# Division of the weight hi/lo split between GpSimd and VectorE, with the ring-slot waits that follow from it

A Trainium2 kernel in raw Bass, reviewed for correctness before it was run.

## The reference

~~~python
import jax
import jax.numpy as jnp
from jax import lax
import numpy as np
D_MODEL = 1024
BATCH = 1
SEQ = 256
DEPTH = 1
D_MIX = 2 * D_MODEL
EPS = 1e-6
NEG_INF = -1e30
ATT_WIDTH = D_MIX // 4
ATT_HEAD_DIM = 64
ATT_HEADS = ATT_WIDTH // ATT_HEAD_DIM
MOBA_BLOCK = 256
MOBA_TOPK = 3
MOBA_Q_CHUNK = 32
SSM_WIDTH = D_MIX // 2
SSM_HEAD_DIM = 64
SSM_HEADS = SSM_WIDTH // SSM_HEAD_DIM
SSM_GROUPS = 2
SSM_STATE = 128
SSM_CONV = 4
SSM_CHUNK = 128
SSM_CONV_DIM = SSM_WIDTH + 2 * SSM_GROUPS * SSM_STATE
MLSTM_WIDTH = D_MIX // 4
MLSTM_HEAD_DIM = 128
MLSTM_HEADS = MLSTM_WIDTH // MLSTM_HEAD_DIM
MLSTM_CONV = 4
MLSTM_CHUNK = 128
FFN_HIDDEN = 11 * D_MODEL // 4
FFN_CONV = 3
PROJ_SIZES = (ATT_WIDTH, ATT_WIDTH, ATT_WIDTH,
              SSM_WIDTH, SSM_CONV_DIM, SSM_HEADS,
              2 * MLSTM_WIDTH, MLSTM_WIDTH, MLSTM_WIDTH,
              MLSTM_HEADS, MLSTM_HEADS)
P_IN = sum(PROJ_SIZES)
kernel_name = "hybrid_moba_ssd_mlstm_convglu"
def rmsnorm(x, w):
    xf = x.astype(jnp.float32)
    y = xf * lax.rsqrt(jnp.mean(xf * xf, axis=-1, keepdims=True) + EPS)
    return (y * w.astype(jnp.float32)).astype(x.dtype)
def causal_dwconv(x, w, b):
    k_width, chans = w.shape
    y = lax.conv_general_dilated(x, w[:, None, :].astype(x.dtype), window_strides=(1,),
                                 padding=[(k_width - 1, 0)],
                                 dimension_numbers=('NWC', 'WIO', 'NWC'),
                                 feature_group_count=chans)
    return y + b.astype(x.dtype)
def split_columns(t, sizes):
    offs = np.cumsum(np.array(sizes))[:-1]
    return jnp.split(t, [int(o) for o in offs], axis=-1)
def moba_attention(q, k, v):
    bsz, seq, heads, dh = q.shape
    n_blocks = -(-seq // MOBA_BLOCK)
    n_gate = max(n_blocks, MOBA_TOPK)
    pad = n_blocks * MOBA_BLOCK - seq
    q = q.transpose(0, 2, 1, 3)
    k = jnp.pad(k.transpose(0, 2, 1, 3), ((0, 0), (0, 0), (0, pad), (0, 0)))
    v = jnp.pad(v.transpose(0, 2, 1, 3), ((0, 0), (0, 0), (0, pad), (0, 0)))
    k_blocks = k.reshape(bsz, heads, n_blocks, MOBA_BLOCK, dh)
    v_blocks = v.reshape(bsz, heads, n_blocks, MOBA_BLOCK, dh)
    k_mean = jnp.mean(k_blocks.astype(jnp.float32), axis=3)
    k_mean = jnp.pad(k_mean, ((0, 0), (0, 0), (0, n_gate - n_blocks), (0, 0)))
    n_chunks = seq // MOBA_Q_CHUNK
    q_chunks = jnp.moveaxis(q.reshape(bsz, heads, n_chunks, MOBA_Q_CHUNK, dh), 2, 0)
    b_idx = jnp.arange(bsz)[:, None, None, None]
    h_idx = jnp.arange(heads)[None, :, None, None]
    slot = jnp.arange(MOBA_TOPK + 1)
    is_routed = slot < MOBA_TOPK
    key_off = jnp.arange(MOBA_BLOCK)
    block_ids = jnp.arange(n_gate)
    scale = dh ** -0.5
    def attend_chunk(args):
        qc, c = args
        start = c * MOBA_Q_CHUNK
        own = start // MOBA_BLOCK
        q_pos = start + jnp.arange(MOBA_Q_CHUNK)
        gate = jnp.einsum('bhqd,bhnd->bhqn', qc.astype(jnp.float32), k_mean)
        gate = jnp.where(block_ids < own, gate, NEG_INF)
        _, top_idx = lax.top_k(gate, MOBA_TOPK)
        top_idx = jnp.minimum(top_idx, n_blocks - 1)
        own_idx = jnp.full(top_idx.shape[:-1] + (1,), own, dtype=top_idx.dtype)
        sel = jnp.concatenate([top_idx, own_idx], axis=-1)
        k_sel = k_blocks[b_idx, h_idx, sel]
        v_sel = v_blocks[b_idx, h_idx, sel]
        s = jnp.einsum('bhqd,bhqrkd->bhqrk', qc, k_sel,
                       preferred_element_type=jnp.float32) * scale
        causal = (own * MOBA_BLOCK + key_off)[None, :] <= q_pos[:, None]
        valid = jnp.where(is_routed[None, :, None], (slot < own)[None, :, None],
                          causal[:, None, :])
        p = jax.nn.softmax(jnp.where(valid, s, NEG_INF), axis=(-2, -1))
        return jnp.einsum('bhqrk,bhqrkd->bhqd', p.astype(v_sel.dtype), v_sel)
    out = lax.map(attend_chunk, (q_chunks, jnp.arange(n_chunks)))
    return out.transpose(1, 0, 3, 2, 4).reshape(bsz, seq, heads * dh)
def mamba2_ssd(z, xbc, dt_raw, conv_w, conv_b, dt_bias, a_log, d_skip, norm_w):
    bsz, seq, _ = z.shape
    hpg = SSM_HEADS // SSM_GROUPS
    n_chunks = seq // SSM_CHUNK
    xbc = jax.nn.silu(causal_dwconv(xbc, conv_w, conv_b)).astype(jnp.float32)
    xs, b_in, c_in = jnp.split(xbc, [SSM_WIDTH, SSM_WIDTH + SSM_GROUPS * SSM_STATE], axis=-1)
    xs = xs.reshape(bsz, n_chunks, SSM_CHUNK, SSM_GROUPS, hpg, SSM_HEAD_DIM)
    b_in = b_in.reshape(bsz, n_chunks, SSM_CHUNK, SSM_GROUPS, SSM_STATE)
    c_in = c_in.reshape(bsz, n_chunks, SSM_CHUNK, SSM_GROUPS, SSM_STATE)
    dt = jax.nn.softplus(dt_raw.astype(jnp.float32) + dt_bias.astype(jnp.float32))
    dt = dt.reshape(bsz, n_chunks, SSM_CHUNK, SSM_GROUPS, hpg)
    a = -jnp.exp(a_log.astype(jnp.float32)).reshape(SSM_GROUPS, hpg)
    log_decay = jnp.cumsum(dt * a, axis=2)
    x_dt = xs * dt[..., None]
    causal = jnp.tril(jnp.ones((SSM_CHUNK, SSM_CHUNK), dtype=bool))[:, :, None, None]
    seg = log_decay[:, :, :, None] - log_decay[:, :, None, :]
    decay = jnp.exp(jnp.where(causal, seg, -jnp.inf))
    cb = jnp.einsum('bclgn,bcsgn->bclsg', c_in, b_in)
    y = jnp.einsum('bclsg,bclsge,bcsgep->bclgep', cb, decay, x_dt)
    to_end = jnp.exp(log_decay[:, :, -1:] - log_decay)
    chunk_states = jnp.einsum('bclgn,bclge,bclgep->bcgepn', b_in, to_end, x_dt)
    chunk_decay = jnp.exp(log_decay[:, :, -1])
    def carry_state(state, inp):
        s_chunk, d_chunk = inp
        return state * d_chunk[..., None, None] + s_chunk, state
    init = jnp.zeros((bsz, SSM_GROUPS, hpg, SSM_HEAD_DIM, SSM_STATE), jnp.float32)
    _, start = lax.scan(carry_state, init,
                        (jnp.moveaxis(chunk_states, 1, 0), jnp.moveaxis(chunk_decay, 1, 0)))
    start = jnp.moveaxis(start, 0, 1)
    y = y + jnp.einsum('bclgn,bcgepn,bclge->bclgep', c_in, start, jnp.exp(log_decay))
    y = y + xs * d_skip.astype(jnp.float32).reshape(SSM_GROUPS, hpg)[:, :, None]
    y = y.reshape(bsz, seq, SSM_WIDTH) * jax.nn.silu(z.astype(jnp.float32))
    y = rmsnorm(y.reshape(bsz, seq, SSM_GROUPS, SSM_WIDTH // SSM_GROUPS),
                norm_w.reshape(SSM_GROUPS, SSM_WIDTH // SSM_GROUPS))
    return y.reshape(bsz, seq, SSM_WIDTH).astype(z.dtype)
def mlstm_chunkwise(qk_pre, v, o_pre, i_pre, f_pre, conv_w, conv_b, i_bias, f_bias, norm_w):
    out_dtype = o_pre.dtype
    bsz, seq, _ = v.shape
    n_chunks = seq // MLSTM_CHUNK
    shp = (bsz, n_chunks, MLSTM_CHUNK, MLSTM_HEADS, MLSTM_HEAD_DIM)
    gshp = shp[:-1]
    qk = jax.nn.silu(causal_dwconv(qk_pre, conv_w, conv_b)).astype(jnp.float32)
    q, k = jnp.split(qk, 2, axis=-1)
    q = q.reshape(shp)
    k = k.reshape(shp) * (MLSTM_HEAD_DIM ** -0.5)
    v = v.astype(jnp.float32).reshape(shp)
    log_i = (i_pre.astype(jnp.float32) + i_bias.astype(jnp.float32)).reshape(gshp)
    log_f = jax.nn.log_sigmoid(f_pre.astype(jnp.float32) + f_bias.astype(jnp.float32)).reshape(gshp)
    cum_f = jnp.cumsum(log_f, axis=2)
    tot_f = cum_f[:, :, -1]
    a = tot_f[:, :, None] - cum_f + log_i
    m_loc = jnp.max(a, axis=2)
    w_loc = jnp.exp(a - m_loc[:, :, None])
    c_loc = jnp.einsum('bclh,bclhd,bclhe->bchde', w_loc, v, k)
    n_loc = jnp.einsum('bclh,bclhe->bche', w_loc, k)
    def carry_state(carry, inp):
        c_st, n_st, m_st = carry
        cl, nl, ml, gc = inp
        m_new = jnp.maximum(gc + m_st, ml)
        s_old = jnp.exp(gc + m_st - m_new)
        s_new = jnp.exp(ml - m_new)
        new = (c_st * s_old[..., None, None] + cl * s_new[..., None, None],
               n_st * s_old[..., None] + nl * s_new[..., None],
               m_new)
        return new, carry
    init = (jnp.zeros((bsz, MLSTM_HEADS, MLSTM_HEAD_DIM, MLSTM_HEAD_DIM), jnp.float32),
            jnp.zeros((bsz, MLSTM_HEADS, MLSTM_HEAD_DIM), jnp.float32),
            jnp.zeros((bsz, MLSTM_HEADS), jnp.float32))
    _, (c_start, n_start, m_start) = lax.scan(
        carry_state, init,
        (jnp.moveaxis(c_loc, 1, 0), jnp.moveaxis(n_loc, 1, 0),
         jnp.moveaxis(m_loc, 1, 0), jnp.moveaxis(tot_f, 1, 0)))
    c_start = jnp.moveaxis(c_start, 0, 1)
    n_start = jnp.moveaxis(n_start, 0, 1)
    m_start = jnp.moveaxis(m_start, 0, 1)
    causal = jnp.tril(jnp.ones((MLSTM_CHUNK, MLSTM_CHUNK), dtype=bool))[:, :, None]
    d = cum_f[:, :, :, None] - cum_f[:, :, None, :] + log_i[:, :, None, :]
    d = jnp.where(causal, d, -jnp.inf)
    inter = cum_f + m_start[:, :, None]
    m_row = jnp.maximum(jnp.max(d, axis=3), inter)
    w_intra = jnp.exp(d - m_row[:, :, :, None])
    w_inter = jnp.exp(inter - m_row)
    scores = jnp.einsum('bcthd,bcshd->bctsh', q, k) * w_intra
    num = (jnp.einsum('bctsh,bcshd->bcthd', scores, v)
           + w_inter[..., None] * jnp.einsum('bchde,bcthe->bcthd', c_start, q))
    den = jnp.sum(scores, axis=3) + w_inter * jnp.einsum('bche,bcthe->bcth', n_start, q)
    h = num / jnp.maximum(jnp.abs(den), jnp.exp(-m_row))[..., None]
    h = rmsnorm(h, norm_w.reshape(MLSTM_HEADS, MLSTM_HEAD_DIM))
    h = jax.nn.sigmoid(o_pre.astype(jnp.float32)).reshape(shp) * h
    return h.reshape(bsz, seq, MLSTM_WIDTH).astype(out_dtype)
def conv_glu(h, w_up, conv_w, conv_b, w_down):
    gate, val = jnp.split(jnp.einsum('bsd,df->bsf', h, w_up), 2, axis=-1)
    gate = causal_dwconv(gate, conv_w, conv_b)
    return jnp.einsum('bsf,fd->bsd', jax.nn.gelu(gate, approximate=False) * val, w_down)
def setup_inputs(seed: int = 0) -> dict:
    key = jax.random.key(seed)
    ks = jax.random.split(key, 24)
    f32 = jnp.float32
    def nrm(k, shape, scale):
        return jax.random.normal(k, shape, f32) * scale
    def gain(k, shape):
        return 1.0 + 0.02 * jax.random.normal(k, shape, f32)
    dt0 = jnp.exp(jax.random.uniform(ks[7], (DEPTH, SSM_HEADS), f32,
                                     minval=float(np.log(1e-3)), maxval=float(np.log(1e-1))))
    return {
        "x": jax.random.normal(ks[0], (BATCH, SEQ, D_MODEL), f32),
        "norm1_w": gain(ks[1], (DEPTH, D_MODEL)),
        "w_in": nrm(ks[2], (DEPTH, D_MODEL, P_IN), D_MODEL ** -0.5),
        "q_norm_w": gain(ks[3], (DEPTH, ATT_HEAD_DIM)),
        "k_norm_w": gain(ks[4], (DEPTH, ATT_HEAD_DIM)),
        "ssm_conv_w": nrm(ks[5], (DEPTH, SSM_CONV, SSM_CONV_DIM), SSM_CONV ** -0.5),
        "ssm_conv_b": nrm(ks[6], (DEPTH, SSM_CONV_DIM), 0.02),
        "ssm_dt_bias": dt0 + jnp.log(-jnp.expm1(-dt0)),
        "ssm_a_log": jnp.log(jax.random.uniform(ks[8], (DEPTH, SSM_HEADS), f32, minval=1.0, maxval=16.0)),
        "ssm_d": gain(ks[9], (DEPTH, SSM_HEADS)),
        "ssm_norm_w": gain(ks[10], (DEPTH, SSM_WIDTH)),
        "mlstm_conv_w": nrm(ks[11], (DEPTH, MLSTM_CONV, 2 * MLSTM_WIDTH), MLSTM_CONV ** -0.5),
        "mlstm_conv_b": nrm(ks[12], (DEPTH, 2 * MLSTM_WIDTH), 0.02),
        "mlstm_i_bias": nrm(ks[13], (DEPTH, MLSTM_HEADS), 0.1),
        "mlstm_f_bias": jnp.linspace(3.0, 6.0, MLSTM_HEADS, dtype=f32)[None, :]
                        + nrm(ks[14], (DEPTH, MLSTM_HEADS), 0.02),
        "mlstm_norm_w": gain(ks[15], (DEPTH, MLSTM_WIDTH)),
        "w_out": nrm(ks[16], (DEPTH, D_MIX, D_MODEL), D_MIX ** -0.5),
        "norm2_w": gain(ks[17], (DEPTH, D_MODEL)),
        "ffn_w_up": nrm(ks[18], (DEPTH, D_MODEL, 2 * FFN_HIDDEN), D_MODEL ** -0.5),
        "ffn_conv_w": nrm(ks[19], (DEPTH, FFN_CONV, FFN_HIDDEN), FFN_CONV ** -0.5),
        "ffn_conv_b": nrm(ks[20], (DEPTH, FFN_HIDDEN), 0.02),
        "ffn_w_down": nrm(ks[21], (DEPTH, FFN_HIDDEN, D_MODEL), FFN_HIDDEN ** -0.5),
    }
def reference(x, norm1_w, w_in, q_norm_w, k_norm_w, ssm_conv_w, ssm_conv_b, ssm_dt_bias,
              ssm_a_log, ssm_d, ssm_norm_w, mlstm_conv_w, mlstm_conv_b, mlstm_i_bias,
              mlstm_f_bias, mlstm_norm_w, w_out, norm2_w, ffn_w_up, ffn_conv_w, ffn_conv_b,
              ffn_w_down):
    bsz, seq, _ = x.shape
    for l in range(DEPTH):
        h = rmsnorm(x, norm1_w[l])
        proj = jnp.einsum('bsd,dp->bsp', h, w_in[l])
        (aq, ak, av, z, xbc, dt_raw, m_qk, m_v, m_o, m_i, m_f) = split_columns(proj, PROJ_SIZES)
        head_shape = (bsz, seq, ATT_HEADS, ATT_HEAD_DIM)
        aq = rmsnorm(aq.reshape(head_shape), q_norm_w[l])
        ak = rmsnorm(ak.reshape(head_shape), k_norm_w[l])
        y_att = moba_attention(aq, ak, av.reshape(head_shape))
        y_ssm = mamba2_ssd(z, xbc, dt_raw, ssm_conv_w[l], ssm_conv_b[l], ssm_dt_bias[l],
                           ssm_a_log[l], ssm_d[l], ssm_norm_w[l])
        y_mlstm = mlstm_chunkwise(m_qk, m_v, m_o, m_i, m_f, mlstm_conv_w[l], mlstm_conv_b[l],
                                  mlstm_i_bias[l], mlstm_f_bias[l], mlstm_norm_w[l])
        mix = jnp.concatenate([y_att, y_ssm, y_mlstm], axis=-1)
        x = x + jnp.einsum('bsm,md->bsd', mix, w_out[l])
        h = rmsnorm(x, norm2_w[l])
        x = x + conv_glu(h, ffn_w_up[l], ffn_conv_w[l], ffn_conv_b[l], ffn_w_down[l])
    return x
_drawn_inputs = setup_inputs
def setup_inputs(seed=0):
    import zlib
    import numpy as np
    out = dict(_drawn_inputs(seed))
    spreads = {}
    factors = {'q_norm_w': 8.0,
     'k_norm_w': 8.0,
     'ssm_conv_b': 2.985,
     'ssm_d': 5.652,
     'ssm_norm_w': 4.766,
     'mlstm_conv_b': 8.0,
     'mlstm_i_bias': 8.0,
     'mlstm_norm_w': 8.0,
     'norm2_w': 4.333,
     'ffn_conv_b': 6.151}
    for name, (base, spread) in spreads.items():
        noise = np.random.default_rng([zlib.crc32(name.encode()), seed]).standard_normal(out[name].shape)
        drawn = base * np.exp(spread * noise) if base else spread * noise
        out[name] = jnp.asarray(drawn.astype(out[name].dtype))
    for name, factor in factors.items():
        out[name] = (out[name] * factor).astype(out[name].dtype)
    return out
~~~

## The kernel before

This version passed the check below.

Parts that the change does not touch are left out, as marked.

~~~python
from contextlib import ExitStack
import concourse.bass as bass
from concourse import mybir
F32 = mybir.dt.float32
F32R = mybir.dt.float32r
ACT = mybir.ActivationFunctionType
ALU = mybir.AluOpType
AX = mybir.AxisListType
P = 128
EPS = 1e-6
NEG = -1e30
def build(nc, A, out):
    _, T, D = A["x"].shape
    NT = T // P
    KD = D // P
    AW, DH = D // 2, 64
    AH = AW // DH
    SW = D
    SH, NG = SW // 64, 2
    MW = D // 2
    MH = MW // P
    FH = A["ffn_w_down"].shape[1]
    FC = FH // P
    FJ = FC // 2
    GC = 512
    SCALE_A = DH ** -0.5
    SCALE_M = float(P) ** -0.5
    VA = 132
    assert (T, D, SH, AH, MH) == (256, 1024, 16, 8, 4) and FC % 2 == 0 and FJ % 2 == 1
    o_z = 3 * AW
    o_xbc = o_z + SW
    o_dt = o_xbc + SW + 2 * NG * P
    o_mqk = o_dt + SH
    o_mv = o_mqk + 2 * MW
    o_mo = o_mv + MW
    o_if = o_mo + MW
    w_in, w_out = A["w_in"][0], A["w_out"][0]
    w_up, w_down = A["ffn_w_up"][0], A["ffn_w_down"][0]
    GROUPS = [o_xbc, o_xbc + GC, o_xbc + 2 * GC, o_mqk, o_mqk + GC, o_mv, 0, AW, o_mo, 2 * AW, o_z, o_z + GC]
    NCONV = 5
    G_MV, G_AQ, G_AK, G_MO, G_AV, G_Z = 5, 6, 7, 8, 9, 10
    OUT_PAIRS = [0, 12, 14, 2, 4, 6, 8, 10]
    U_OUT = 2 * len(GROUPS)
    U_FFN = U_OUT + len(OUT_PAIRS)
    POOL_UNITS = (4, 6, 8, 10, 12)
    NR = 3
    with ExitStack() as ctx:
        def sb(name, shape, dt=F32):
            return ctx.enter_context(nc.sbuf_tensor(name, shape, dt))
        def sem(name):
            return ctx.enter_context(nc.semaphore(name))
        x_sb = sb("x_sb", [P, NT, D])
        wraw = sb("wraw", [P, NR, 2048])
        whi = sb("whi", [P, NR, 2048], F32R)
        wlo = sb("wlo", [P, NR, 2048], F32R)
        hT_hi = sb("hT_hi", [P, KD, T], F32R)
        hT_lo = sb("hT_lo", [P, KD, T], F32R)
        mixT_hi = sb("mixT_hi", [P, 8, T], F32R)
        mixT_lo = sb("mixT_lo", [P, 8, T], F32R)
        xn = sb("xn", [P, NT, D])
        stat = sb("stat", [P, 40])
        par = sb("par", [P, P + 4 * FC + 2])
        ident = sb("ident", [P, P])
        cmask = sb("cmask", [P, 384])
        ones = sb("ones", [16, P])
        one_hot = sb("one_hot", [16, 16], F32R)
        bias3 = sb("bias3", [P, 4])
        expa = sb("expa", [16, 1])
        Dbc = sb("Dbc", [P, SH])
        ld = sb("ld", [16, T])
        ld_hi = sb("ld_hi", [16, T], F32R)
        ld_lo = sb("ld_lo", [16, T], F32R)
        mrow_hi = sb("mrow_hi", [4, T], F32R)
        mrow_lo = sb("mrow_lo", [4, T], F32R)
        mrow = sb("mrow", [4, T])
        mstart = sb("mstart", [4, 1])
        cols = sb("cols", [P, 6 * 16 + 5 * 4])
        sums = sb("sums", [P, AH, 8])
        sums2 = sb("sums2", [P, 2, NT * AH])
        vaug = sb("vaug", [P, NT, MH, VA])
        mqkT = sb("mqkT", [P, 8, T])
        acc = sb("acc", [P, 2, 2, T])
        junk = acc[:, :, :, :].rearrange("p a b t -> p (a b t)")
        xbcT = sb("xbcT", [P, 12, T])
        qkT = xbcT
        v_att = xbcT[:, 8:12, :].rearrange("p c t -> p (c t)").rearrange("p (c n) -> p c n", c=NT)
        so_b = sb("so_b", [P, 1024])
        so = so_b[:, :].rearrange("p (c n) -> p c n", c=NT)
        seg_b = sb("seg_b", [P, 2048])
        seg = seg_b[:, :].rearrange("p (a c h l) -> p a c h l", a=2, c=NT, h=4)
        prow1, prow2 = seg_b[:, 0:P], seg_b[0:4 * FC + 2, P:2 * P]
        w24 = seg_b[:, 2 * P:2 * P + KD * 68].rearrange("p (k n) -> p k n", k=KD)
        pr = seg_b[:, 0:5 * 384].rearrange("p (a n) -> p a n", a=5)
        xdt_b = sb("xdt_b", [P, 2048])
        xdt = xdt_b[:, :].rearrange("p (c n) -> p c n", c=NT)
        pT = xdt_b[:, 0:4 * 384].rearrange("p (a n) -> p a n", a=4)
        r_u, r_e, r_v, r_l = (xdt_b[0:16, i * 512:(i + 1) * 512].rearrange("r (a t) -> r a t", a=2) for i in range(4))
        sz_b = sb("sz_b", [P, 2048])
        sz = sz_b[:, :].rearrange("p (c n) -> p c n", c=NT)
        qk_rows = sz_b[:, :].rearrange("p (i n) -> p i n", i=2)
        r_li, r_cumf, r_g, r_enm, r_wi = (sz_b[0:4, i * T:(i + 1) * T] for i in range(5))
        r_dec = sz_b[0:16, 5 * T:6 * T]
        r_dta = sz_b[0:16, 6 * T:7 * T]
        xw_b = sb("xw_b", [P, 1056])
        ktok = xw_b[:, 0:512].rearrange("p (h e) -> p h e", h=MH)
        Cst = xw_b[:, 512:512 + MH * VA].rearrange("p (h e) -> p h e", h=MH)
        Wm_b = sb("Wm_b", [P, NT * MH * VA])
        Wm = Wm_b[:, 0:1024].rearrange("p (h c t) -> p h c t", h=MH, c=NT)
        w24hi, w24lo = (m[:, :, :].rearrange("p c t -> p (c t)")[:, 0:KD * 68].rearrange("p (k n) -> p k n", k=KD)
                        for m in (mixT_hi, mixT_lo))
        nu = Wm_b[:, :].rearrange("p (c h e) -> p c h e", c=NT, h=MH)
        st_b = sb("st_b", [P, 1024])
        Sst = st_b[:, :].rearrange("p (g n) -> p g n", g=NG)
        sw = st_b[:, :].rearrange("p (c h t) -> p c h t", c=NT, h=MH)
        cb_b = sb("cb_b", [P, 512])
        cbT = cb_b[:, :].rearrange("p (g c l) -> p g c l", g=NG, c=NT)
        glu = cb_b[:, :].rearrange("p (i t) -> p i t", i=2)
        btok = sb("btok", [P, NG, P])
        gT_hi = mixT_hi[:, 0:4, :].rearrange("p (a i) t -> p a i t", a=2)
        gT_lo = mixT_lo[:, 0:4, :].rearrange("p (a i) t -> p a i t", a=2)
        pj = [ctx.enter_context(nc.psum_tensor(f"pj{i}", [P, 1024], F32)) for i in range(2)]
        mx = [ctx.enter_context(nc.psum_tensor(f"mx{i}", [P, 1024], F32)) for i in range(2)]
        bank = [mx[0][:, 0:512], mx[0][:, 512:1024], mx[1][:, 0:512], mx[1][:, 512:1024]]
        four = mx[1][:, :].rearrange("p (b x) -> p b x", b=2)[:, :, 0:2 * VA] \
            .rearrange("p b (h e) -> p b h e", e=VA)[:, :, :, 0:P + 1]
        def four_of(ap):
            return ap.rearrange("p (b h) e -> p b h e", b=2)[:, :, :, 0:P + 1]
        C_DT, C_LD, C_DTE, C_EL = (0, 16), (32, 48), 64, 80
        C_G, C_ENM, C_WI = (96, 100), (104, 108), 112
        p_n1, p_n2, p_scw, p_scb, p_mcw, p_mcb, p_mn, p_sn = 0, 8, 16, 64, 76, 108, 116, 120
        p_fcw, p_fcb, p_qn = P, P + 3 * FC, P + 4 * FC
        names = """x_in0 x_in1 norm_in par_in small_in consts wdma0 wdma1 wdma2 hi_done lo_done lo_pool unit_done
            par_T par_cols ssq1 ms1 rt1 xn_rows hT_ps hi_T lo_T w24_hi w24_lo small_ps
            rows_abs rows_e rows_v rows_l expa_r rows_mx rows_ex rows_sc cols_ps cols_ready
            mb_ps w_exp w_sel vec conv_base conv_done conv_act mv_ready mo_ready av_ready z_ready
            xs_ps xs_done bc_ps bc_copied st_ps st_copied inter_ps inter_done
            one_hot_ready ldb_ps seg_exp seg_masked mt_ready y_ps y_added
            kt_ps ktok_ready sc_ps sw_ready cst_ps cst_copied num0_ps nu_part int1_ps int1_done num1_ps
            h_ready mnorm_sq mnorm_ssq mnorm_rt ml_rows mlT_ps mlT_hi mlT_lo rows_hi rows_lo
            qk_sq qk_ms qk_rt qk_rows qkT_ps qk_normed s_ps p_masked p_exp p_scaled pT_ps pT_copied o_ps att_hi att_lo
            yg_ready yg_ssq yg_ms yg_rt ssm_rows ssmT_ps ssmT_hi ssmT_lo
            x2_ps x2_ready ssq2 ms2 rt2 x2_rows h2_ps h2_hi h2_lo
            gbase gtap gconv gact gprod ghi glo last_ps res_ready out_done""".split()
        s = type("Signals", (), {name: sem(name) for name in names})
        wdma = [s.wdma0, s.wdma1, s.wdma2]
        block = ctx.enter_context(nc.Block())
        def in_unit(u):
            g, half = divmod(u, 2)
            return w_in[half * 512:half * 512 + 512, GROUPS[g]:GROUPS[g] + GC].rearrange("(k p) n -> p k n", p=P)
        def out_unit(i):
            return w_out[OUT_PAIRS[i] * P:(OUT_PAIRS[i] + 2) * P, :].rearrange("(k p) n -> p k n", p=P)
        def up_unit(j, half, first_col):
            return w_up[half * 512:half * 512 + 512, bass.ds(j * 256 + first_col, 256)].rearrange("(k p) n -> p k n", p=P)
        def down_unit(j):
            return w_down[bass.ds(j * 256, 256), :].rearrange("(k p) n -> p k n", p=P)
        def step_unit(i, c):
            return i * 3 + (U_FFN + 2 + c)
        def step_slot(c):
            return (U_FFN + 2 + c) % NR
        def landed(u):
            total = 0
            for v in range(u % NR, u + 1, NR):
                q = v - U_FFN
                is_up = 0 <= q < 2 or (2 <= q < 2 + 3 * (FJ - 1) and (q - 2) % 3 < 2)
                total += 32 if is_up else 16
            return total
        def step_landed(i, c):
            return i * (16 if c == 2 else 32) + landed(U_FFN + 2 + c)
        def up_count(i):
            return U_FFN + 2 if isinstance(i, int) and i == 0 else i * 3 + (U_FFN + 1)
        def ffn_steps(eng, step):
            step(0, 0, first=True)
            with eng.Fori(0, (FJ - 3) // 2) as m:
                step(m * 2 + 1, 1)
                step(m * 2 + 2, 0)
            step(FJ - 2, (FJ - 2) % 2, last=True)
        def lo_ready(eng, u):
            if isinstance(u, int) and u in POOL_UNITS:
                eng.wait_ge(s.lo_pool, POOL_UNITS.index(u) + 1)
            elif isinstance(u, int):
                eng.wait_ge(s.lo_done, u + 1 - sum(v < u for v in POOL_UNITS))
            else:
                eng.wait_ge(s.lo_done, u + (1 - len(POOL_UNITS)))
        @block.sync
        def _(sp):
            def slot_free(u):
                if not isinstance(u, int) or u >= NR:
                    lo_ready(sp, u - NR)
            def dst(slot, k):
                return wraw[:, slot, :].rearrange("p (k n) -> p k n", k=k)
            def load_rows(name, row):
                view = "d k (c p) -> (d k c) p" if name.endswith("conv_w") else "d (c p) -> (d c) p"
                src = A[name].rearrange(view, p=P)
                return sp.dma_start(prow1[row:row + src.shape[0], :], src)
            def load_small():
                for c, n_, o in ((0, 16, o_dt), (32, 4, o_if + 4), (64, 4, o_if)):
                    sp.dma_start(w24[:, :, c:c + n_], w_in[:, o:o + n_].rearrange("(k p) n -> p k n", p=P)).then_inc(s.small_in, 16)
                for i, (name, r, h) in enumerate((("ssm_dt_bias", 0, 16), ("mlstm_f_bias", 0, 4), ("mlstm_i_bias", 64, 4),
                                                  ("ssm_a_log", 0, 16))):
                    sp.dma_start(bias3[r:r + h, i:i + 1], A[name].rearrange("d h -> h d")).then_inc(s.small_in, 16)
                sp.dma_start(Dbc[:, :], A["ssm_d"].to_broadcast([P, SH])).then_inc(s.small_in, 16)
            def load_params():
                for name, row in (("norm2_w", 8), ("ssm_conv_w", 16), ("ssm_conv_b", 64), ("mlstm_conv_w", 76),
                                  ("mlstm_conv_b", 108), ("mlstm_norm_w", 116), ("ssm_norm_w", 120)):
                    load_rows(name, row).then_inc(s.par_in, 16)
                sp.dma_start(prow2[0:3 * FC, :], A["ffn_conv_w"].rearrange("d k (c p) -> (d k c) p", p=P)).then_inc(s.par_in, 16)
                sp.dma_start(prow2[3 * FC:4 * FC, :], A["ffn_conv_b"].rearrange("d (c p) -> (d c) p", p=P)).then_inc(s.par_in, 16)
                for r, name in enumerate(("q_norm_w", "k_norm_w")):
                    for h in range(2):
                        sp.dma_start(prow2[4 * FC + r:4 * FC + r + 1, 64 * h:64 * h + 64], A[name]).then_inc(s.par_in, 16)
            sp.dma_start(x_sb[:, 0, :], A["x"][0, 0:P, :]).then_inc(s.x_in0, 16)
            sp.dma_start(x_sb[:, 1, :], A["x"][0, P:T, :]).then_inc(s.x_in1, 16)
            load_rows("norm1_w", 0).then_inc(s.norm_in, 16)
            for u in range(U_OUT):
                if u == 1:
                    load_small()
                elif u == 2:
                    load_params()
                slot_free(u)
                sp.dma_start(dst(u % NR, 4), in_unit(u)).then_inc(wdma[u % NR], 16)
            for i in range(len(OUT_PAIRS)):
                slot_free(U_OUT + i)
                sp.dma_start(dst((U_OUT + i) % NR, 2), out_unit(i)).then_inc(wdma[(U_OUT + i) % NR], 16)
            def load_up(u, slot, j, half):
                slot_free(u)
                d = dst(slot, 4)
                sp.dma_start(d[:, :, 0:256], up_unit(j, half, 0)).then_inc(wdma[slot], 16)
                sp.dma_start(d[:, :, 256:512], up_unit(j, half, FH)).then_inc(wdma[slot], 16)
            def load_down(u, slot, j):
                slot_free(u)
                sp.dma_start(dst(slot, 2), down_unit(j)).then_inc(wdma[slot], 16)
            for half in range(2):
                load_up(U_FFN + half, (U_FFN + half) % NR, 0, half)
            with sp.Fori(0, FJ - 1) as i:
                for half in range(2):
                    load_up(step_unit(i, half), step_slot(half), i + 1, half)
                load_down(step_unit(i, 2), step_slot(2), i)
            load_down(step_unit(FJ - 1, 0), step_slot(0), FJ - 1)
            sp.wait_ge(s.res_ready, 2)
            sp.dma_start(out[0, 0:P, :], x_sb[:, 0, :]).then_inc(s.out_done, 16)
            for half in range(2):
                cs = slice(half * 512, (half + 1) * 512)
                sp.wait_ge(s.res_ready, 3 + half)
                sp.dma_start(out[0, P:T, cs], x_sb[:, 1, cs]).then_inc(s.out_done, 16)
            sp.wait_ge(s.out_done, 16 * 3)
        NCONST = 10
        @block.gpsimd
        def _(pool):
# ... lines 249 to 267 left out
            def split(u):
                pool.wait_ge(s.hi_done, u + 1)
                nc.gpsimd.tensor_tensor(wlo[:, u % NR, :], wraw[:, u % NR, :], whi[:, u % NR, :].bitcast(F32),
                                        ALU.subtract).then_inc(s.lo_pool, 1)
            for u in POOL_UNITS:
                if u < 10:
                    split(u)
            pool.wait_ge(s.w_exp, MH * NT)
            wv = Wm_b[:, 0:1024].rearrange("p (a t) -> p a t", t=P)
            pool.affine_select(out=wv, in_=wv, compare_op=ALU.is_ge, fill=0.0, base=0,
                               pattern=[[0, MH * NT], [1, P]], channel_multiplier=-1).then_inc(s.w_sel, 1)
            for u in POOL_UNITS:
                if 10 <= u < 13:
                    split(u)
            for j in range(4):
                pool.wait_ge(s.seg_exp, 4 * NT * (j + 1))
                gv = seg_b[:, (j % 2) * 1024:(j % 2 + 1) * 1024].rearrange("p (a l) -> p a l", l=P)
                pool.affine_select(out=gv, in_=gv, compare_op=ALU.is_ge, fill=0.0, base=0,
                                   pattern=[[0, 8], [1, P]], channel_multiplier=-1).then_inc(s.seg_masked, 1)
            for u in POOL_UNITS:
                if u >= 13:
                    split(u)
# ... lines 290 to 539 left out
        def _(dve):
# ... lines 541 to 551 left out
            def split(u, slot=None):
                if isinstance(u, int) and u in POOL_UNITS:
                    return
                if slot is None:
# ... lines 556 to 1219 left out
_INS = ["x", "norm1_w", "w_in", "q_norm_w", "k_norm_w", "ssm_conv_w", "ssm_conv_b", "ssm_dt_bias", "ssm_a_log", "ssm_d",
        "ssm_norm_w", "mlstm_conv_w", "mlstm_conv_b", "mlstm_i_bias", "mlstm_f_bias", "mlstm_norm_w", "w_out", "norm2_w",
        "ffn_w_up", "ffn_conv_w", "ffn_conv_b", "ffn_w_down"]
def kernel(**inputs):
# ... lines 1224 to 1229 left out
    for name in _INS:
        a = _np.ascontiguousarray(inputs[name])
        arrays[f"in_{name}"] = a
        args[name] = nc.dram_tensor(f"in_{name}", a.shape, _mybir.dt.from_np(a.dtype), kind="ExternalInput").ap()
    shape = inputs["x"].shape
    result = nc.dram_tensor("out_x", shape, _mybir.dt.from_np(_np.dtype("float32")), kind="ExternalOutput").ap()
# ... lines 1236 to 1239 left out
~~~

## The change

Each fp32 weight unit is split into a high and a low float32r part, and GpSimd takes the low-part subtraction of the units listed in `POOL_UNITS` off VectorE. The change adds unit 33, the second half of the first FFN up-projection load, so that GpSimd does that subtraction after its masking work and VectorE is freer as the FFN starts. `lo_ready` and VectorE's `split` both derive their behaviour from the tuple, so their counts are meant to follow.

~~~diff
--- before.py
+++ after.py
@@ -41,9 +41,9 @@
     G_MV, G_AQ, G_AK, G_MO, G_AV, G_Z = 5, 6, 7, 8, 9, 10
     OUT_PAIRS = [0, 12, 14, 2, 4, 6, 8, 10]
     U_OUT = 2 * len(GROUPS)
     U_FFN = U_OUT + len(OUT_PAIRS)
-    POOL_UNITS = (4, 6, 8, 10, 12)
+    POOL_UNITS = (4, 6, 8, 10, 12, 33)
     NR = 3
     with ExitStack() as ctx:
         def sb(name, shape, dt=F32):
             return ctx.enter_context(nc.sbuf_tensor(name, shape, dt))
~~~

## The check

The check is the build for the chip, then a run in the instruction-level simulator with its race detector on. The run must end, and the outputs must be finite and agree with the reference within bounds. The ways it can end:

A. it passes
B. a data race: two accesses to the same memory (SBUF, PSUM or DRAM) that nothing orders, a PSUM bank conflict among them
C. a semaphore race: a wait that different increments can meet, or an increment or clear that is not ordered with a wait and can change what the wait sees
D. deadlock or hang: instructions wait on each other for ever, whether the build finds the cycle, the simulator stops, or the run times out
E. NaN or inf turns up in an output or on the way
F. wrong values: finite, but they differ from the reference by more than the check allows
G. a read of memory that was never written or still holds another tile's data, or an access out of bounds
H. the build refuses the kernel: no space, an operand or instruction that the hardware rules do not allow, or a check of the builder such as low-precision accumulation
I. the chip stops the program with an error

## The review, before the run

**Numbering.** `GROUPS` has 12 entries, so `U_OUT = 24` and `U_FFN = 32`. Units 24–31 are the output projection, and 32 and 33 are the two halves of up-projection j=0. `step_unit(i, c) = i*3 + 34 + c` covers the rest. With `NR = 3`, unit u uses slot u % 3.

**GpSimd side.** Unit 33 falls in the `if u >= 13` loop, after the four `seg_masked` rounds, so earlier Pool work keeps its order. `split(33)` waits `hi_done >= 34` and raises `lo_pool` to 6. `POOL_UNITS.index(33) + 1` is also 6. No hang is visible here, unless Pool work in the omitted lines feeds the output projection.

**VectorE side.** `split` returns early for an integer u in the tuple, so unit 33 no longer raises `lo_done`. The sum of `v < u` is unchanged for every integer u up to 32. Integer units from 34 subtract 6, which is right.

**Symbolic units.** The last branch is `eng.wait_ge(s.lo_done, u + (1 - len(POOL_UNITS)))`. It assumes every Pool unit lies below u. That held while the largest entry was 12. Now it subtracts 6 for any symbolic u, including values at or below 33.

The SP loop reaches such values. `with sp.Fori(0, FJ - 1) as i` calls `load_up(step_unit(i, half), ...)`, and `slot_free(u)` waits `lo_ready(sp, u - NR)`. At i = 0:

- Unit 34, slot 1, must wait for unit 31. That needs `lo_done >= 31 + 1 - 5 = 27`. The code waits for 31 − 5 = 26, which unit 30 satisfies.
- Unit 35, slot 2, must wait for unit 32, `lo_done >= 28`. The code waits for 27, met by unit 31.
- Unit 36, slot 0, must wait for unit 33, now `lo_pool >= 6`. The code waits `lo_done >= 28`, met by unit 32. Nothing on SP waits for the Pool subtraction.

From i = 1 the formula is right: unit 37 waits for unit 34 with 29 = 35 − 6.

**Does anything else order unit 34?** The preceding SP load is unit 33, whose `slot_free` waits on integer 30, `lo_done >= 26`. So the first loop wait is already satisfied, and unit 34 is issued directly behind unit 33. `lo_done = 26` says nothing about unit 31. Its DMA, its hi read and VectorE's subtract all touch `wraw[:, 1, :]` and are unordered with the new DMA write. The Trainium skill's DMA page says that DMAs on one queue are not ordered by issue, only by waiting on the completion semaphore. The hi stage's own waits protect `whi` and `wlo`; they do not hold back the DMA into `wraw`. Every earlier load is protected by an exact count, so this is the first bad overlap.

**Secondary effects.** Units 31 and 34 both increment `wdma1`. With unit 34 issued early, its increments may meet the wait for unit 31, which is a semaphore ambiguity. However, the DMA's write into `wraw` comes before its completion increment, so the memory conflict should be reported first. With detection off, unit 31's weights could be replaced by up-projection weights, giving finite wrong values.

If the tensor engine waits only on the last unit of the first FFN pair, integer 33 now checks `lo_pool` and no longer checks `lo_done` itself. That code is omitted, and it runs later anyway.

**Safe.** Shapes, PSUM use, numerics and allocation are unchanged. Pool's subtraction is the same SBUF operation already used for five units. `landed` does not depend on `POOL_UNITS`.

**Least trusted place:** the symbolic branch of `lo_ready`, as used by `slot_free` on the first trip of SP's FFN loop.

Chances: A 3%, B 78%, C 9%, D 5%, E 1%, F 3%, G 1%, H 0%, I 0%.

Forecast: B

## The result

The version failed with a data race.

~~~text
RaceCondition: Single-core race (core 0)
WRITE(wraw) without proper synchronization with prior op READ(wraw) which is Activation instruction #190, but this WRITE is only synchronized with Activation instructions through #189. The current op is SDMA packets on HWDGE queue of SP (qSPDynamicHW) engines 0,1,2,3,4,5,6,7,8,9,10,11,12,13,14,15 (#60 on engine 0).
Prior Instruction I-607 : ACT TensorCopy wait:S[unit_done]>=29 out=[dt.float32r@whi_set+2048:[[6144, 128], [1, 2048]]] in=[dt.float32@wraw_set+2048:[[6144, 128], [1, 2048]]]  update:S[hi_done]++1
Current Instruction I-159 :  SP DMACopy out=[dt.float32@wraw_set+2048:[[6144, 128], [512, 4], [1, 256]], R64[SP_bcreg0_lo:SP_bcreg0_hi]] in=[dt.float32@in_ffn_w_up_set:R[SP_tmp_157][[5632, 128], [720896, 4], [1, 256]], R64[SP_bcreg0_lo:SP_bcreg0_hi]] queue=qSPDynamicHW mode=Copy oob_is_err=True cce_op=AluOpType.bypass single_packet=False ant_dge_precooked=True  update:S[wdma1]+=16
~~~

## The repair

A later version passed the same check. Against the failing version:

~~~diff
--- before.py
+++ after.py
@@ -36,19 +36,19 @@
     o_if = o_mo + MW
     w_in, w_out = A["w_in"][0], A["w_out"][0]
     w_up, w_down = A["ffn_w_up"][0], A["ffn_w_down"][0]
     GROUPS = [o_xbc, o_xbc + GC, o_xbc + 2 * GC, o_mqk, o_mqk + GC, o_mv, 0, AW, o_mo, 2 * AW, o_z, o_z + GC]
     NCONV = 5
     G_MV, G_AQ, G_AK, G_MO, G_AV, G_Z = 5, 6, 7, 8, 9, 10
     OUT_PAIRS = [0, 12, 14, 2, 4, 6, 8, 10]
     U_OUT = 2 * len(GROUPS)
     U_FFN = U_OUT + len(OUT_PAIRS)
-    POOL_UNITS = (4, 6, 8, 10, 12, 33)
+    POOL_UNITS = (3, 5, 7, 9, 11)
     NR = 3
     with ExitStack() as ctx:
         def sb(name, shape, dt=F32):
             return ctx.enter_context(nc.sbuf_tensor(name, shape, dt))
         def sem(name):
             return ctx.enter_context(nc.semaphore(name))
         x_sb = sb("x_sb", [P, NT, D])
         wraw = sb("wraw", [P, NR, 2048])
         whi = sb("whi", [P, NR, 2048], F32R)
~~~

## Why

**The fault.** The edit puts 33 into `POOL_UNITS`, but one line derives its count from the tuple on an assumption that 33 breaks. `lo_ready` ends with

`eng.wait_ge(s.lo_done, u + (1 - len(POOL_UNITS)))`

This is right only if every Pool unit is smaller than u. The integer branch counts exactly, with `sum(v < u for v in POOL_UNITS)`. The symbolic branch subtracts the whole length.

**Where symbolic u is small.** In SP's loop, `step_unit(i, c)` is `i * 3 + (U_FFN + 2 + c)`, with `U_FFN` = 32. On the first trip its values are 34, 35 and 36. `slot_free` passes `u - NR`, so `lo_ready` sees 31, 32 and 33 as register expressions. None of these exceeds 33.

**The arithmetic for unit 34.** It goes into slot 34 % 3 = 1, last filled by unit 31.
- VectorE skips Pool units, so after unit 30 `lo_done` is 31 − 5 = 26, and after unit 31 it is 27.
- With five entries the wait was 31 − 4 = 27, which is correct.
- With six entries it is 31 − 5 = 26, met by unit 30.
- The load before it, unit 33, takes the integer branch for unit 30 and waits for 30 + 1 − 5 = 26 as well. Unit 34's wait therefore adds nothing.

**The message.** The write is at `wraw_set+2048`, which is slot 1. It reads `in_ffn_w_up_set` through a register and updates `wdma1`, so it is the loop's `load_up`. The prior operation is the ACT copy from `wraw_set+2048` with `wait:S[unit_done]>=29`. Unit 31 reuses the `whi` slot of unit 28, and 29 is the count that covers units 0 to 28 if `unit_done` rises once per unit (the code that raises it is left out above), so the copy is read as unit 31's hi conversion. The write is then unit 34's, on the first trip. SP is ordered after ACT only "through #189", one instruction short of that read. That fits a threshold one too low.

**Two more waits are short by the same rule.** Unit 35 waits for 27 where unit 32 needs 28. Unit 36 must wait for unit 33's subtraction, which now raises `lo_pool`. SP instead waits for `lo_done` 28, which unit 32 meets. The run stopped before reporting either.

**The repair.** It sets `POOL_UNITS = (3, 5, 7, 9, 11)`. What cures the race is that 33 is gone and the length is five again. Every entry is below 31, so the symbolic offset of 1 − 5 = −4 is exact and the three first-trip waits become 27, 28 and 29. Those are the counts after units 31, 32 and 33 on VectorE. The ordering is really restored, not merely hidden from the detector.

The move from even to odd units has nothing to do with this fault, since only the count and the largest entry matter here. Returning to the old tuple `(4, 6, 8, 10, 12)` is the smallest repair, and that version passed.

`lo_ready` itself is untouched, so any Pool unit of 31 or above would break it again. Keeping 33 on GpSimd would need SP's first-trip waits to cover units 31, 32 and 33, for example by taking that trip out of the `Fori` so that the integer branch applies (not run).

**Not settled.** The evidence does not show whether unit 31's VectorE subtraction was still pending when the DMA started, or how far the outputs would have been off. Nor does it show whether 33 would pass with SP's waits corrected.

## On a chip

Yes, it could do harm: nothing on SP holds unit 34's DMA until unit 31's raw weights have been read, so the hi copy or the low-part subtraction may take up-projection bytes and give finite wrong values. This rests on the code's wait counts and on the Trainium skill's "The Big Picture" page, which calls unsynchronised access by independent engines a real hazard. Whether the timing would actually collide on a chip is not shown.

## The review in hindsight

The forecast was right in letter and in cause. The deciding step was to ask whether "every Pool unit lies below u" still held and then to evaluate the symbolic branch at the smallest values SP gives it. That yielded 26 where 27 was needed for unit 34 in slot 1. It also noticed that unit 33's own wait is already 26, so no earlier SP wait covers the gap. The message confirms the slot, the loop's up-projection load and unit 31's hi read. The ordering stops one ACT instruction short of that read. No real flaw.

## What to carry to other kernels

When a tuple decides which engine does a piece of work, list every wait whose count is derived from it and recompute each for the new entry, above all the waits with loop variables. A closed form such as "subtract the length" is valid only past the last entry, so evaluate it at the smallest value the loop reaches, including the lag of the buffer ring. A threshold that is too low by one is met sooner, so the build may accept it and that wait adds no hang of its own; here the race detector saw it as a DMA write into a slot still being read.
